# A change to a kernel

A Trainium2 kernel in raw Bass. Each change is traced through the code before it is run; then its result is given, and at the end why.

## The inputs

From the reference program:

~~~python
D_MODEL = 1024
BATCH = 1
SEQ = 2048
DEPTH = 1
MIX_WIDTH = D_MODEL
GROUP_WIDTH = MIX_WIDTH // 4
ATTN_HEADS = 4
ATTN_QK_DIM = GROUP_WIDTH // ATTN_HEADS // 2
ATTN_V_DIM = 2 * ATTN_QK_DIM
Q_BLOCK = 128
CONF_KERNEL = 31
SHORT_KERNEL = 3
POOL_WINDOWS = (2, 4, 8, 16)
POOL_GROUPS = len(POOL_WINDOWS)
POOL_GROUP_DIM = GROUP_WIDTH // POOL_GROUPS
D_FF = 4 * D_MODEL
EPS = 1e-6
N_MOD = 6
A_QK = ATTN_HEADS * 2 * ATTN_QK_DIM
A_V = ATTN_HEADS * ATTN_V_DIM
B_IN = 2 * GROUP_WIDTH
C_IN = 3 * GROUP_WIDTH
D_IN = GROUP_WIDTH
IN_WIDTH = 2 * A_QK + A_V + B_IN + C_IN + D_IN
IN_SPLITS = (A_QK, 2 * A_QK, 2 * A_QK + A_V, 2 * A_QK + A_V + B_IN, 2 * A_QK + A_V + B_IN + C_IN)
kernel_name = 'hybrid_parallel_headgroup_adaln_trunk'
_drawn_inputs = setup_inputs
def setup_inputs(seed: int = 0) -> dict:
    key = jax.random.key(seed)
    ks = jax.random.split(key, 24)
    f32 = jnp.float32
    nrm = lambda k, shape, sd: jax.random.normal(k, shape, f32) * sd
    L = DEPTH
    return {
        'x': nrm(ks[0], (BATCH, SEQ, D_MODEL), 1.0),
        'c': nrm(ks[1], (BATCH, D_MODEL), 1.0),
        'w_ada': nrm(ks[2], (L, D_MODEL, N_MOD * D_MODEL), D_MODEL ** -0.5),
        'b_ada': nrm(ks[3], (L, N_MOD * D_MODEL), 0.02),
        'norm1_g': 1.0 + nrm(ks[4], (L, D_MODEL), 0.02),
        'norm2_g': 1.0 + nrm(ks[5], (L, D_MODEL), 0.02),
        'w_in': nrm(ks[6], (L, D_MODEL, IN_WIDTH), D_MODEL ** -0.5),
        'w_out': nrm(ks[7], (L, MIX_WIDTH, D_MODEL), MIX_WIDTH ** -0.5),
        'q_norm_g': 1.0 + nrm(ks[8], (L, ATTN_QK_DIM), 0.02),
        'k_norm_g': 1.0 + nrm(ks[9], (L, ATTN_QK_DIM), 0.02),
        'lam_params': nrm(ks[10], (L, 4, ATTN_QK_DIM), 0.1),
        'attn_sub_g': 1.0 + nrm(ks[11], (L, ATTN_V_DIM), 0.02),
        'conf_dw_w': nrm(ks[12], (L, CONF_KERNEL, GROUP_WIDTH), CONF_KERNEL ** -0.5),
        'conf_dw_b': nrm(ks[13], (L, GROUP_WIDTH), 0.02),
        'conf_ln_g': 1.0 + nrm(ks[14], (L, GROUP_WIDTH), 0.02),
        'conf_ln_b': nrm(ks[15], (L, GROUP_WIDTH), 0.02),
        'short_conv_w': nrm(ks[16], (L, SHORT_KERNEL, GROUP_WIDTH), SHORT_KERNEL ** -0.5),
        'pool_w': nrm(ks[17], (L, POOL_GROUPS, POOL_GROUP_DIM, POOL_GROUP_DIM), POOL_GROUP_DIM ** -0.5),
        'pool_scale': 1.0 + nrm(ks[18], (L, GROUP_WIDTH), 0.1),
        'w_ff1': nrm(ks[19], (L, D_MODEL, D_FF), D_MODEL ** -0.5),
        'w_ff2': nrm(ks[20], (L, D_FF, D_MODEL), D_FF ** -0.5),
    }
def setup_inputs(seed=0):
    import zlib
    import numpy as np
    out = dict(_drawn_inputs(seed))
    spreads = {}
    factors = {'norm1_g': 3.268,
     'norm2_g': 14.17,
     'q_norm_g': 23.894,
     'k_norm_g': 22.683,
     'lam_params': 8.0,
     'attn_sub_g': 64.0,
     'conf_dw_b': 64.0,
     'conf_ln_g': 64.0,
     'conf_ln_b': 64.0,
     'pool_scale': 8.0}
    for name, (base, spread) in spreads.items():
        noise = np.random.default_rng([zlib.crc32(name.encode()), seed]).standard_normal(out[name].shape)
        drawn = base * np.exp(spread * noise) if base else spread * noise
        out[name] = __import__('jax').numpy.asarray(drawn.astype(out[name].dtype))
    for name, factor in factors.items():
        out[name] = (out[name] * factor).astype(out[name].dtype)
    return out
~~~

## The kernel

This version passes the check below. Parts that the changes do not touch are left out, as marked.

~~~python
from contextlib import ExitStack
import concourse.bass as bass
from concourse import mybir
F32 = mybir.dt.float32
F32R = mybir.dt.float32r
ALU = mybir.AluOpType
ACT = mybir.ActivationFunctionType
AX = mybir.AxisListType
P = 128
SEQ = 2048
D = 1024
DC = D // P
NT = SEQ // P
HALF = SEQ // 2
HT = HALF // P
BLK = 512
NB = HALF // BLK
GW = 256
GC = GW // P
D_FF = 4 * D
HEADS, QKD, VD = 4, 32, 64
MAPS = 2 * HEADS
# ... lines 23 to 25 left out
TAPS = 31
STAPS = 3
# ... lines 28 to 34 stand in the diff
KC_OUT = 4
FG = D_FF // GW
C_ITEMS = KC_OUT + 2 * FG
BROADCASTS = 10
R_C, R_B, R_N1, R_N2 = 0, 8, 56, 64
R_DWB, R_LNG, R_LNB, R_PSC, R_END1 = 72, 74, 76, 78, 80
# ... lines 41 to 54 stand in the diff
    out = [("stack", u // HEADS + 1, u % HEADS)] if u // HEADS + 1 < NT else []
    return out + [("att", j, f) for j in range(NT // 4) for f in range(GC) if u == 16 * j + 21 + f]
FILLS = [("stack", 0, f) for f in range(4)] + [x for u in range(STEPS) for x in fills_of(u)]
FILL_NO = {x: n for n, x in enumerate(FILLS)}
# ... lines 59 to 75 left out
def trunk(nc, x, c, w_ada, b_ada, norm1_g, norm2_g, w_in, w_out, q_norm_g, k_norm_g, lam_params,
# ... lines 77 to 79 left out
    with ctx:
        KB = 1024
        base = 16512
        def sb(name, kb, shape, dt=F32):
            return nc.alloc_sbuf_tensor_at("sb_" + name, shape, dt, offset=base + int(kb * KB))
# ... lines 85 to 91 left out
        ones_mean = sb("ones_mean", 1.5, [P, P])
        pool_blk = sb("pool_blk", 2, [P, GC, P])
        col1 = sb("col1", 3, [P, R_END1])
        col2 = sb("col2", 3.375, [P, R_END2])
# ... lines 96 to 99 left out
        silu_c = sb("silu_c", 5.125, [P, DC])
        gain1 = sb("gain1", 5.1875, [P, DC])
        shift1 = sb("shift1", 5.25, [P, DC])
        gain2 = sb("gain2", 5.3125, [P, DC])
        shift2 = sb("shift2", 5.375, [P, DC])
# ... lines 105 to 108 left out
        diag_sum = sb("diag_sum", 5.8125, [P, 2 * DC])
        eps_col, lam_neg = small[:, 0:1], small[:, 1:2]
        gate_row = sb("gate_row", 6, [P, 2, D])
# ... lines 112 to 116 left out
        gated = sb("gated", 126, [P, GC, HALF])
        acc = sb("acc", 134, [P, GC, HALF])
        at = 150
        x_in = [sb(f"x_in{s}", at + 4 * s, [P, D]) for s in range(2)]
        h_tmp = sb("h_tmp", 158, [P, DC, P])
        conf = sb("conf", 162, [P, GC, TAPS - 1 + HALF])
# ... lines 123 to 131 stand in the diff
        win_b = sb("win_b", 189.5, [P, POOL_HALO + BLK])
        ada = sb("ada", 191.75, [P, 2 * D])
        qk_sq = sb("qk_sq", 199.75, [P, BLK])
        qkv_out = [sb(f"qkv_out{s}", 201.75 + 2 * s, [P, BLK]) for s in range(2)]
# ... lines 136 to 162 left out
        psum = ctx.enter_context(nc.psum_tensor("ps", [P, 8, BLK], F32))
        ps_t = psum[:, 0:2, :].rearrange("p a b -> p (a b)").rearrange("p (k t) -> p k t", t=P)
        tab_ld, bc_ld, dve_chain, act_chain, pool_chain = [sem(n) for n in (
            "tab_ld", "bc_ld", "dve_chain", "act_chain", "pool_chain")]
# ... lines 167 to 170 left out
        ada_ld, ada_used = sem("ada_ld"), sem("ada_used")
# ... lines 172 to 179 left out
        proj_ready = sem("proj_ready")
        qsq_ready, qss_ready, qrms_ready, qn_ready = [sem(n) for n in (
            "qsq_ready", "qss_ready", "qrms_ready", "qn_ready")]
        qkv_ready, qkv_st = sem("qkv_ready"), [sem(f"qkv_st{s}") for s in range(2)]
        v_ready, gated_ready, conf_ready, conv_ready, prod_ready, short_ready = [sem(n) for n in (
            "v_ready", "gated_ready", "conf_ready", "conv_ready", "prod_ready", "short_ready")]
        lnd_ready, lnsq_ready, lnsd_ready, lnz_ready, lny_ready, lnsig_ready, lnout_ready = [sem(n) for n in (
            "lnd_ready", "lnsq_ready", "lnsd_ready", "lnz_ready", "lny_ready", "lnsig_ready", "lnout_ready")]
        ud_ready, win_ready, pool_y, halo_saved, poolout_ready = [sem(n) for n in (
            "ud_ready", "win_ready", "pool_y", "halo_saved", "poolout_ready")]
        stage_st, ln_st, mod2_ready = [sem("stage_st0"), sem("stage_st1")], sem("ln_st"), sem("mod2_ready")
# ... lines 191 to 204 left out
            "ff1_mm", "relu_ready", "sq_ready", "uhi_ready", "u_ready")]
        ff2_mm, ff2_read, out_st = [sem(n) for n in ("ff2_mm", "ff2_read", "out_st")]
# ... lines 207 to 213 stand in the diff
            kind, h, a, b = OUTS[o]
            if kind == "qk":
# ... lines 216 to 234 left out
        def used(w):
            h, i = divmod(w, NI)
            if i < 3:
                last = ("v", h, HT - 2, 0) if i == 2 else ("qk", h, HT - 1, 0)
            else:
# ... lines 240 to 248 stand in the diff
            return v_turn(h, t) % 2
        def stores_before_qk(n):
            return qk_turn(n) // 2
        def stores_before_v(h, t):
            return v_turn(h, t) // 2
        def stores_of_stage(n, short):
            return (2 * NB * GC * (n // (NB * GC)) + NB * GC * short + n % (NB * GC)) // 2
# ... lines 256 to 279 left out
        def _(sp):
# ... lines 281 to 300 left out
            def load_w_in(w):
                if w:
                    raw_free(w)
                c0 = ITEMS[w % NI][1]
                sp.dma_start(by_k8(w_raw[:, :]), w_in_v[:, :, c0:c0 + GW]).then_inc(w_ld, 16)
# ... lines 306 to 319 left out
            def load_ada(h, k):
                if h * DC + k:
                    sp.wait_ge(ada_used, h * DC + k)
                gate0, norm0 = (2 + 3 * h) * D, (3 + h) * D
                sp.dma_start(ada[:, 0:D], w_ada_v[:, k, gate0:gate0 + D]).then_inc(ada_ld, 16)
                sp.dma_start(ada[:, D:2 * D], w_ada_v[:, k, norm0:norm0 + D]).then_inc(ada_ld, 16)
            def store_qk(n):
                sp.wait_ge(qk_ready, n + 1)
                s = slot_of_qk(n)
                sp.dma_start(qkv_v[:, n, 0:2 * GW], qkv_out[s][:, :]).then_inc(qkv_st[s], 16)
            def store_v(h, t):
                s = slot_of_v(h, t)
                sp.wait_ge(v_ready, h * HT // 2 + t // 2 + 1)
                sp.dma_start(qkv_v[:, h * HT + t:h * HT + t + 2, 2 * GW:3 * GW],
                             qkv_out[s][:, :].rearrange("p (t d) -> p t d", t=2)).then_inc(qkv_st[s], 16)
            def store_mixer(h, chunk, ready):
                for b in range(NB):
                    for cc in range(GC):
                        n = chan_no(h, cc, b)
                        t0 = h * HALF + b * BLK
                        sp.wait_ge(ready, n + 1)
                        sp.dma_start(mix_v[:, chunk + cc, t0:t0 + BLK], stage[n % 2][:, :]).then_inc(stage_st[n % 2], 16)
# ... lines 342 to 381 stand in the diff
                sp.wait_ge(qkv_st[s], 16 * (NT + NT // 2) // 2)
                sp.wait_ge(stage_st[s], 16 * 4 * NB * GC // 2)
            sp.wait_ge(proj_ready, len(OUTS))
            sp.wait_ge(mod2_ready, 2)
            sp.wait_ge(h_ready, NT)
# ... lines 387 to 463 left out
        def _(pool):
            links = [0]
            def link(ins):
                links[0] += 1
                ins.then_inc(pool_chain, 1)
                pool.wait_ge(pool_chain, links[0])
# ... lines 470 to 487 left out
            def windows(n, cc):
# ... lines 489 to 494 left out
                last = pool.tensor_tensor(out=win_b[:, 3:end], in0=win_a[:, 3:end], in1=win_a[:, 1:end - 2], op=ALU.add)
                if cc:
                    link(last)
                    link(pool.tensor_tensor(out=win_a[:, 7:end], in0=win_b[:, 7:end], in1=win_b[:, 3:end - 4], op=ALU.add))
                    last = pool.tensor_tensor(out=win_b[:, 15:end], in0=win_a[:, 15:end], in1=win_a[:, 7:end - 8], op=ALU.add)
                last.then_inc(win_ready, 1)
            def ln_out(h):
                for b in range(NB):
# ... lines 503 to 509 stand in the diff
                if h:
                    ln_out(0)
                for b in range(NB):
# ... lines 513 to 515 left out
            def split_tail(n, a):
                pool.wait_ge(split_hi, 2 * n + a + 1)
                hi, lo = heads_tails(a)
                src = qk_in[n % 2][:, a, :].rearrange("p (m o d) -> p m o d", o=1, d=QKD).to_broadcast([P, MAPS, 2, QKD])
# ... lines 520 to 531 left out
        def _(act):
# ... lines 533 to 538 left out
            def w_in_head(w):
                w_head(w, w % 3, (w_ld, 16 * (w + 1)), used(w - 3) if w >= 3 else None)
# ... lines 541 to 544 left out
            def modulate(n, tmp, gain, shift):
                act.wait_ge(xt_ready, n + 1)
                if n:
                    act.wait_ge(h_ready, n)
                for k in range(DC):
                    last = A(tmp[:, k, :], ps_t[:, k, :], ACT.Identity, scale=gain[:, k:k + 1], bias=shift[:, k:k + 1])
                last.then_inc(hmod_ready, 1)
            def h_head(n, tmp):
                act.wait_ge(hmod_ready, n + 1)
                t = n % HT
                A(h_hi[:, :, t * P:(t + 1) * P], tmp[:, :, :], ACT.Copy).then_inc(hhi_ready, 1)
# ... lines 556 to 573 left out
            def qk_square(n):
                o = OUT_NO["qk", n // HT, n % HT, 0]
                act.wait_ge(proj_ready, o + 1)
                if n:
                    act.wait_ge(qss_ready, n)
                A(qk_sq[:, :], bank(o), ACT.Square).then_inc(qsq_ready, 1)
                act.wait_ge(qss_ready, n + 1)
# ... lines 581 to 603 stand in the diff
                        o = OUT_NO[kind, h, cc, b]
                        act.wait_ge(proj_ready, o + 1)
                        evacuate(o, cc, b, chan_no(h, cc, b))
            def to_ud(o, cc, b, n):
                if n >= GC:
                    act.wait_ge(halo_saved, n - GC + 1)
                A(ud[:, cc, POOL_HALO:], bank(o), ACT.Copy).then_inc(ud_ready, 1)
            def to_gated(func):
                def evacuate(o, cc, b, n):
                    A(gated[:, cc, b * BLK:(b + 1) * BLK], bank(o), func).then_inc(gated_ready, 1)
                return evacuate
            def to_pool_stage(o, cc, b, n):
# ... lines 616 to 662 stand in the diff
                if a == 0:
                    act.wait_ge(qk_ld[n % 2], 16 * (n // 2 + 1))
                if n:
                    act.wait_ge(x_fill, FILL_NO["stack", n - 1, 2 * a + 1] + 1)
                src = qk_in[n % 2][:, a, :].rearrange("p (m o d) -> p m o d", o=1, d=QKD).to_broadcast([P, MAPS, 2, QKD])
                A(hi, src, ACT.Copy).then_inc(split_hi, 1)
            def read_fill(x):
                kind, i, f = FILLS[x]
                act.wait_ge(x_fill, x + 1)
                if kind == "stack":
                    m0, src = 4 * (f % 2), psum[:, 7, :].rearrange("p (m t) -> p m t", m=4)
                    dst = q_stack[i % 2][:, m0:m0 + 4, :] if f < 2 else k_stack[:, m0:m0 + 4, i * P:(i + 1) * P]
# ... lines 675 to 796 left out
        def _(dve):
            V = nc.vector
            links = [0]
            def mark(ins):
                links[0] += 1
                ins.then_inc(dve_chain, 1)
                return links[0]
            def link(ins):
                dve.wait_ge(dve_chain, mark(ins))
# ... lines 806 to 817 left out
            def h_tail(n, tmp):
                t = n % HT
                dve.wait_ge(hhi_ready, n + 1)
                tok = slice(t * P, (t + 1) * P)
                V.tensor_tensor(out=h_lo[:, :, tok], in0=tmp[:, :, :], in1=f32(h_hi[:, :, tok]),
                                op=ALU.subtract).then_inc(h_ready, 1)
# ... lines 824 to 827 left out
            def w_in_tail(w):
                w_tail(w, w % 3)
# ... lines 830 to 833 left out
            def columns(rows, n, tmp):
                blocks = tmp.rearrange("p (m c) -> p m c", c=P)
                link(V.tensor_tensor(out=blocks, in0=rows.rearrange("p a n -> p (a n)").rearrange("p (m c) -> p m c", c=P),
                                     in1=ident[:, :].rearrange("p (o c) -> p o c", o=1).to_broadcast([P, n, P]), op=ALU.mult))
                link(V.tensor_reduce(out=diag_sum[:, 0:n], in_=blocks, axis=AX.X, op=ALU.add))
# ... lines 839 to 872 left out
            def qk_sums(n):
                dve.wait_ge(qsq_ready, n + 1)
                V.tensor_reduce(out=small[:, 32:48], in_=qk_sq[:, :].rearrange("p (a d) -> p a d", d=QKD),
                                axis=AX.X, op=ALU.add).then_inc(qss_ready, 1)
            def qk_normalise(n):
# ... lines 878 to 880 left out
                if stores_before_qk(n):
                    dve.wait_ge(qkv_st[s], 16 * stores_before_qk(n))
                r = small[:, 64:80].rearrange("p (a o) -> p a o", o=1).to_broadcast([P, 2 * MAPS, QKD])
                V.tensor_tensor(out=qkv_out[s][:, :].rearrange("p (a d) -> p a d", d=QKD),
# ... lines 885 to 922 stand in the diff
                y = pool_in[:, cc, b * BLK:(b + 1) * BLK]
                first = POOL_HALO if h == b == 0 else 0
                for part, win in ((slice(0, 64), win_a), (slice(64, P), win_b)):
# ... lines 926 to 930 left out
                    last = V.scalar_tensor_tensor(out=y[part, first:BLK], in0=win[part, POOL_HALO + first:],
                                                  scalar=inv_win[part, cc:cc + 1], in1=ud[part, cc, POOL_HALO + first:],
                                                  op0=ALU.mult, op1=ALU.subtract)
# ... lines 934 to 940 stand in the diff
                    n = h * HT + t
# ... lines 942 to 1030 stand in the diff
                i, s = u // HEADS, u % 3
                nch = len(sc_chunks(i))
# ... lines 1033 to 1176 left out
        def _(pe):
# ... lines 1178 to 1185 left out
            def transposes(n, src):
                pe.wait_ge(xn_ready, n + 1)
                if n:
                    pe.wait_ge(hmod_ready, n)
                for k in range(DC):
                    ins = nc.tensor.transpose(ps_t[:, k, :], src[:, k * P:(k + 1) * P], ident[:, :])
                ins.then_inc(xt_ready, 1)
# ... lines 1193 to 1195 left out
            nc.tensor.transpose(psum[:, 1, 0:R_END2], table2[:, :], ident[0:R_END2, 0:R_END2]).then_inc(tab_t, 1)
            pe.wait_ge(siluc_ready, 1)
            for k in range(DC):
                pe.wait_ge(ada0_ld[k % 4], 16 * (k // 4 + 1))
                for m in range(4):
                    ins = M(psum[:, 2 + m, :], silu_c[:, k:k + 1].to_broadcast([P, P]), ada_first[k % 4][:, m * BLK:(m + 1) * BLK],
                            start=(k == 0), stop=(k == DC - 1), skip_group_check=True)
                ins.then_inc(ada0_used if k < DC - 1 else mod1_mm, 1)
# ... lines 1204 to 1211 stand in the diff
                return by_k8(part[w % 3][:, :])
            def project_rows(h, t, w, dst):
# ... lines 1214 to 1223 stand in the diff
                        col, tok = slice(cc * P, (cc + 1) * P), slice(b * BLK, (b + 1) * BLK)
                        ins = mm3(bank(o), [(wh[:, k, col], wl[:, k, col], h_hi[:, k, tok], h_lo[:, k, tok])
                                            for k in range(DC)])
                        ins.then_inc(proj_ready, 1)
            def modulation(h, k):
# ... lines 1229 to 1258 stand in the diff
                    free(o)
                    item_ready(w0)
# ... lines 1261 to 1279 stand in the diff
                        free(o)
                        pe.wait_ge(pool_y, chan_no(h, cc, b) + 1)
                        if h == 0 and b == 0 and cc == 0:
# ... lines 1283 to 1294 stand in the diff
            def fill(x):
                kind, i, f = FILLS[x]
                if x:
                    pe.wait_ge(x_read, x)
                if kind == "stack":
                    a = f // 2
                    pe.wait_ge(split_lo, 2 * i + a + 1)
                    src = f32((k_split if a else q_split)[:, :, :, :]).rearrange("p m s d -> p m (s d)")
# ... lines 1303 to 1456 left out
~~~

## The check

Each version is built for the chip and then run in the instruction-level simulator with its race detector on. The run must end, and the outputs must be finite and agree with the reference within bounds. A version can fail by a data race, a semaphore race, a deadlock, NaN or inf, wrong values, a read of memory that it has not written, or a refusal by the build. The simulator fills memory that was never written with NaN and refuses most reads of bytes that still belong to an earlier tile.

## Change 1, to the kernel above

~~~diff
--- before.py
+++ after.py
@@ -28,7 +28,7 @@
 POOL_HALO = 16
 NEG = -1.0e30
 Q0, K0, V0, VAL0, GATE0, BG0, CG0, XC0, UD0 = range(0, 9 * GW, GW)
-ITEMS = [("q", Q0), ("k", K0), ("v", V0), ("ud", UD0), ("gate", GATE0), ("val", VAL0),
+ITEMS = [("q", Q0), ("k", K0), ("v", V0), ("gate", GATE0), ("val", VAL0), ("ud", UD0),
          ("cg", CG0), ("xc", XC0), ("bg", BG0)]
 NI = len(ITEMS)
 ITEM = DC * GW
@@ -41,14 +41,17 @@
 R_DWW, R_SW, R_END2 = 0, 62, 68
 def projections():
     chan = [(b, c) for b in range(NB) for c in range(GC)]
-    ln = lambda h: [("ln", h, b, s) for b in range(NB) for s in (0, 1)]
     out = []
+    def ln(h, b):
+        return [("ln", h, b, s) for s in (0, 1)]
     for h in range(2):
-        out += [("qk", h, t, 0) for t in range(HT)] + [("v", h, t, 0) for t in range(0, HT, 2)]
-        out += ln(0) if h else []
-        for kind in ("ud", "gate", "pool", "val", "cg", "xc", "bg"):
+        for t in range(0, HT, 2):
+            out += [("qk", h, t, 0), ("qk", h, t + 1, 0), ("v", h, t, 0)]
+        for kind in ("gate", "val", "ud", "cg", "pool", "xc", "bg"):
+            if h and kind in ("gate", "val", "bg"):
+                out += {"gate": ln(0, 0), "val": ln(0, 1), "bg": ln(1, 0)}[kind]
             out += [(kind, h, c, b) for b, c in chan]
-    return out + ln(1)
+    return out + ln(1, 1)
 UNITS = NT * HEADS
 STEPS = UNITS + 7
 def fills_of(u):
@@ -123,9 +126,9 @@
         halo2 = sb("halo2", 170.25, [P, GC, 2])
         prod = sb("prod", 170.5, [P, GC, 2 + HALF])
         pool_in = sb("pool_in", 170.5, [P, GC, HALF])
-        ln_sq = sb("ln_sq", 170.5, [P, GC, BLK])
-        ln_sig = sb("ln_sig", 174.5, [P, BLK])
-        ln_rs = sb("ln_rs", 176.5, [P, BLK])
+        ln_sq = [sb(f"ln_sq{h}", k, [P, GC, BLK]) for h, k in enumerate((170.5, 191.75))]
+        ln_sig = [sb(f"ln_sig{h}", k, [P, BLK]) for h, k in enumerate((174.5, 195.75))]
+        ln_rs = [sb(f"ln_rs{h}", k, [P, BLK]) for h, k in enumerate((176.5, 197.75))]
         stage = [sb(f"stage{s}", 179 + 2 * s, [P, BLK]) for s in range(2)]
         ud = sb("ud", 183, [P, GC, POOL_HALO + BLK])
         win_a = sb("win_a", 187.25, [P, POOL_HALO + BLK])
@@ -207,7 +210,7 @@
         OUTS = projections()
         OUT_NO = {o: n for n, o in enumerate(OUTS)}
         def bank(o):
-            return psum[:, 2 + o % 3, :]
+            return psum[:, (2, 3, 4, 7)[o % 4], :]
         def chan_no(h, cc, b):
             return (h * NB + b) * GC + cc
         def released(o):
@@ -240,9 +243,9 @@
                 last = (ITEMS[i][0], h, GC - 1, NB - 1)
             return proj_ready, OUT_NO[last] + 1
         def qk_turn(n):
-            return (n // HT) * (HT + HT // 2) + n % HT
+            return n // 2 * 3 + n % 2
         def v_turn(h, t):
-            return h * (HT + HT // 2) + HT + t // 2
+            return (h * HT + t) // 2 * 3 + 2
         def slot_of_qk(n):
             return qk_turn(n) % 2
         def slot_of_v(h, t):
@@ -342,40 +345,46 @@
             def store_ln(h):
                 sp.wait_ge(lnout_ready, GC * NB * (h + 1))
                 sp.dma_start(mix_v[:, 2:4, h * HALF:(h + 1) * HALF], acc[:, :, :]).then_inc(ln_st, 16)
+            def store_turn(n):
+                store_qk(n)
+                if n % 2:
+                    store_v(n // HT, n % HT - 1)
+            load_w_in(1)
             for h in range(2):
                 w0 = h * NI
                 for t in range(HT):
                     n = h * HT + t
                     if t == 0:
-                        load_w_in(w0 + 1)
-                    if t == 2:
                         load_w_in(w0 + 2)
                     if n + 2 < NT:
                         load_x(n + 2)
-                    if t >= 1:
-                        store_qk(n - 1)
-                load_ada(h, 0)
-                store_qk(h * HT + HT - 1)
-                load_w_in(w0 + 3)
-                for t in range(0, HT, 2):
-                    store_v(h, t)
+                    if t >= 2:
+                        store_turn(n - 2)
+                    if t == 2:
+                        load_w_in(w0 + 3)
+                    if t == 3:
+                        load_ada(h, 0)
+                store_turn(h * HT + HT - 2)
+                load_w_in(w0 + 4)
+                store_turn(h * HT + HT - 1)
                 load_ada(h, 1)
-                load_w_in(w0 + 4)
+                load_w_in(w0 + 5)
+                load_w_in(w0 + 6)
+                load_ada(h, 2)
+                load_ada(h, 3)
                 if h:
                     store_ln(0)
-                load_ada(h, 2)
-                load_w_in(w0 + 5)
-                load_ada(h, 3)
+                load_w_in(w0 + 7)
+                load_ada(h, 4)
+                load_w_in(w0 + 8)
+                load_ada(h, 5)
+                if h == 0:
+                    load_w_in(NI)
+                load_ada(h, 6)
                 store_mixer(h, 6, poolout_ready)
-                load_w_in(w0 + 6)
-                load_ada(h, 4)
-                load_w_in(w0 + 7)
-                load_ada(h, 5)
-                load_w_in(w0 + 8)
-                load_ada(h, 6)
+                load_ada(h, 7)
                 if h == 0:
-                    load_w_in(w0 + NI)
-                load_ada(h, 7)
+                    load_w_in(NI + 1)
                 store_mixer(h, 4, short_ready)
             store_ln(1)
             for s in range(2):
@@ -503,7 +512,7 @@
                     for cc in range(GC):
                         pool.wait_ge(lnsig_ready, chan_no(h, cc, b) + 1)
                         y = acc[:, cc, b * BLK:(b + 1) * BLK]
-                        pool.tensor_tensor(out=y, in0=y, in1=ln_sig[:, :], op=ALU.mult).then_inc(lnout_ready, 1)
+                        pool.tensor_tensor(out=y, in0=y, in1=ln_sig[h][:, :], op=ALU.mult).then_inc(lnout_ready, 1)
             for h in range(2):
                 for t in range(HT):
                     norm_gain(h * HT + t)
@@ -581,23 +590,22 @@
                 if n:
                     act.wait_ge(qn_ready, n)
                 A(small[:, 48:64], small[:, 32:48], ACT.Sqrt, bias=eps_col, scale=1.0 / QKD).then_inc(qrms_ready, 1)
-            def layer_norm(h):
-                for b in range(NB):
-                    m, blk = h * NB + b, slice(b * BLK, (b + 1) * BLK)
-                    act.wait_ge(lnd_ready, m + 1)
-                    A(ln_sq[:, :, :], acc[:, :, blk], ACT.Square).then_inc(lnsq_ready, 1)
-                    o = OUT_NO["ln", h, b, 1]
-                    act.wait_ge(proj_ready, o + 1)
-                    A(ln_rs[:, :], bank(o), ACT.Sqrt, bias=eps_col).then_inc(lnsd_ready, 1)
-                    act.wait_ge(lnz_ready, m + 1)
-                    for cc in range(GC):
-                        y, n = acc[:, cc, blk], GC * m + cc
-                        A(y, y, ACT.Identity, scale=col1[:, R_LNG + cc:R_LNG + cc + 1],
-                          bias=col1[:, R_LNB + cc:R_LNB + cc + 1]).then_inc(lny_ready, 1)
-                        act.wait_ge(lny_ready, n + 1)
-                        if n:
-                            act.wait_ge(lnout_ready, n)
-                        A(ln_sig[:, :], y, ACT.Sigmoid).then_inc(lnsig_ready, 1)
+            def layer_norm(h, b):
+                m, blk = h * NB + b, slice(b * BLK, (b + 1) * BLK)
+                act.wait_ge(lnd_ready, m + 1)
+                A(ln_sq[h][:, :, :], acc[:, :, blk], ACT.Square).then_inc(lnsq_ready, 1)
+                o = OUT_NO["ln", h, b, 1]
+                act.wait_ge(proj_ready, o + 1)
+                A(ln_rs[h][:, :], bank(o), ACT.Sqrt, bias=eps_col).then_inc(lnsd_ready, 1)
+                act.wait_ge(lnz_ready, m + 1)
+                for cc in range(GC):
+                    y, n = acc[:, cc, blk], GC * m + cc
+                    A(y, y, ACT.Identity, scale=col1[:, R_LNG + cc:R_LNG + cc + 1],
+                      bias=col1[:, R_LNB + cc:R_LNB + cc + 1]).then_inc(lny_ready, 1)
+                    act.wait_ge(lny_ready, n + 1)
+                    if n:
+                        act.wait_ge(lnout_ready, n)
+                    A(ln_sig[h][:, :], y, ACT.Sigmoid).then_inc(lnsig_ready, 1)
             def each_block(kind, h, evacuate):
                 for b in range(NB):
                     for cc in range(GC):
@@ -616,47 +624,55 @@
                 if n >= 2:
                     act.wait_ge(stage_st[n % 2], 16 * stores_of_stage(n, False))
                 A(stage[n % 2][:, :], bank(o), ACT.Copy, scale=col1[:, R_PSC + cc:R_PSC + cc + 1]).then_inc(poolout_ready, 1)
+            def copy_v(h, t):
+                o, s = OUT_NO["v", h, t, 0], slot_of_v(h, t)
+                act.wait_ge(proj_ready, o + 1)
+                if stores_before_v(h, t):
+                    act.wait_ge(qkv_st[s], 16 * stores_before_v(h, t))
+                A(qkv_out[s][:, :], bank(o), ACT.Copy).then_inc(v_ready, 1)
             for h in range(2):
                 w0 = h * NI
                 for t in range(HT):
                     n = h * HT + t
+                    if t + 1 < HT:
+                        modulate(n + 1, h_tmp, gain1, shift1)
+                        h_head(n + 1, h_tmp)
                     if n + 2 < NT:
                         rms_root(n + 2)
                     if t:
                         qk_square(n - 1)
-                    if t + 1 < HT:
-                        modulate(n + 1, h_tmp, gain1, shift1)
-                        h_head(n + 1, h_tmp)
-                    if t == 2:
+                    if t >= 2 and t % 2 == 0:
+                        copy_v(h, t - 2)
+                    if t == 0:
                         w_in_head(w0 + 2)
+                w_in_head(w0 + 3)
                 qk_square(h * HT + HT - 1)
-                w_in_head(w0 + 3)
-                for t in range(0, HT, 2):
-                    o, s = OUT_NO["v", h, t, 0], slot_of_v(h, t)
-                    act.wait_ge(proj_ready, o + 1)
-                    act.wait_ge(qkv_st[s], 16 * stores_before_v(h, t))
-                    A(qkv_out[s][:, :], bank(o), ACT.Copy).then_inc(v_ready, 1)
+                copy_v(h, HT - 2)
+                w_in_head(w0 + 4)
                 if h:
-                    layer_norm(0)
-                w_in_head(w0 + 4)
-                each_block("ud", h, to_ud)
+                    layer_norm(0, 0)
                 w_in_head(w0 + 5)
                 if h:
                     act.wait_ge(prod_ready, NB * GC * h)
                 each_block("gate", h, to_gated(ACT.Sigmoid))
+                w_in_head(w0 + 6)
+                if h:
+                    layer_norm(0, 1)
+                w_in_head(w0 + 7)
+                each_block("ud", h, to_ud)
+                w_in_head(w0 + 8)
+                act.wait_ge(conf_ready, NB * GC * (h + 1))
+                each_block("cg", h, to_gated(ACT.Copy))
                 each_block("pool", h, to_pool_stage)
-                w_in_head(w0 + 6)
-                act.wait_ge(conf_ready, NB * GC * (h + 1))
-                w_in_head(w0 + 7)
-                each_block("cg", h, to_gated(ACT.Copy))
-                w_in_head(w0 + 8)
                 if h == 0:
                     w_in_head(NI)
+                    w_in_head(NI + 1)
                     modulate(HT, h_tmp, gain1, shift1)
                     act.wait_ge(*used(NI - 1))
                     h_head(HT, h_tmp)
-                    w_in_head(NI + 1)
-            layer_norm(1)
+                else:
+                    layer_norm(1, 0)
+            layer_norm(1, 1)
             act.wait_ge(proj_ready, len(OUTS))
             def split_head(n, a):
                 hi, lo = heads_tails(a)
@@ -885,38 +901,40 @@
                                 in0=bank(OUT_NO["qk", n // HT, n % HT, 0]).rearrange("p (a d) -> p a d", d=QKD),
                                 in1=r, op=ALU.mult).then_inc(qn_ready, 1)
             def conv_taps(h):
-                marks = []
-                for j in range(TAPS):
-                    for cc in range(GC):
-                        w, src, dst = col2[:, R_DWW + GC * j + cc:R_DWW + GC * j + cc + 1], conf[:, cc, j:j + HALF], acc[:, cc, :]
-                        if j == 0:
-                            if h and cc == 0:
-                                dve.wait_ge(ln_st, 16)
-                            ins = V.tensor_scalar(dst, src, w, col1[:, R_DWB + cc:R_DWB + cc + 1], ALU.mult, ALU.add)
-                        else:
-                            dve.wait_ge(dve_chain, marks[-GC])
-                            ins = V.scalar_tensor_tensor(out=dst, in0=src, scalar=w, in1=dst, op0=ALU.mult, op1=ALU.add)
-                        if j == TAPS - 1 and cc == GC - 1:
-                            ins.then_inc(conv_ready, 1)
-                        else:
-                            marks.append(mark(ins))
-                        yield
-                dve.wait_ge(conv_ready, h + 1)
+                for b in range(NB):
+                    marks = []
+                    dve.wait_ge(conf_ready, NB * GC * h + GC * (b + 1))
+                    for j in range(TAPS):
+                        for cc in range(GC):
+                            w = col2[:, R_DWW + GC * j + cc:R_DWW + GC * j + cc + 1]
+                            src, dst = conf[:, cc, b * BLK + j:b * BLK + j + BLK], acc[:, cc, b * BLK:(b + 1) * BLK]
+                            if j == 0:
+                                if h and b == 0 and cc == 0:
+                                    dve.wait_ge(ln_st, 16)
+                                ins = V.tensor_scalar(dst, src, w, col1[:, R_DWB + cc:R_DWB + cc + 1], ALU.mult, ALU.add)
+                            else:
+                                dve.wait_ge(dve_chain, marks[-GC])
+                                ins = V.scalar_tensor_tensor(out=dst, in0=src, scalar=w, in1=dst, op0=ALU.mult, op1=ALU.add)
+                            if j == TAPS - 1 and cc == GC - 1:
+                                ins.then_inc(conv_ready, 1)
+                            else:
+                                marks.append(mark(ins))
+                            yield
+                dve.wait_ge(conv_ready, NB * (h + 1))
                 link(V.tensor_copy(conf[:, :, 0:TAPS - 1], conf[:, :, HALF:HALF + TAPS - 1]))
             def pump(taps, n):
                 for _ in range(n):
                     next(taps, None)
-            def layer_norm(h):
-                for b in range(NB):
-                    blk = slice(b * BLK, (b + 1) * BLK)
-                    o = OUT_NO["ln", h, b, 0]
-                    dve.wait_ge(proj_ready, o + 1)
-                    V.tensor_tensor(out=acc[:, 0, blk], in0=acc[:, 0, blk], in1=bank(o), op=ALU.subtract)
-                    V.tensor_tensor(out=acc[:, 1, blk], in0=acc[:, 1, blk], in1=bank(o), op=ALU.subtract).then_inc(lnd_ready, 1)
-                    dve.wait_ge(lnsd_ready, h * NB + b + 1)
-                    link(V.reciprocal(ln_rs[:, :], ln_rs[:, :]))
-                    V.tensor_tensor(out=acc[:, 0, blk], in0=acc[:, 0, blk], in1=ln_rs[:, :], op=ALU.mult)
-                    V.tensor_tensor(out=acc[:, 1, blk], in0=acc[:, 1, blk], in1=ln_rs[:, :], op=ALU.mult).then_inc(lnz_ready, 1)
+            def layer_norm(h, b):
+                blk = slice(b * BLK, (b + 1) * BLK)
+                o = OUT_NO["ln", h, b, 0]
+                dve.wait_ge(proj_ready, o + 1)
+                V.tensor_tensor(out=acc[:, 0, blk], in0=acc[:, 0, blk], in1=bank(o), op=ALU.subtract)
+                V.tensor_tensor(out=acc[:, 1, blk], in0=acc[:, 1, blk], in1=bank(o), op=ALU.subtract).then_inc(lnd_ready, 1)
+                dve.wait_ge(lnsd_ready, h * NB + b + 1)
+                link(V.reciprocal(ln_rs[h][:, :], ln_rs[h][:, :]))
+                V.tensor_tensor(out=acc[:, 0, blk], in0=acc[:, 0, blk], in1=ln_rs[h][:, :], op=ALU.mult)
+                V.tensor_tensor(out=acc[:, 1, blk], in0=acc[:, 1, blk], in1=ln_rs[h][:, :], op=ALU.mult).then_inc(lnz_ready, 1)
             def pooled(h, cc, b):
                 n = chan_no(h, cc, b)
                 dve.wait_ge(win_ready, n + 1)
@@ -934,7 +952,40 @@
                 last.then_inc(pool_y, 1)
                 dve.wait_ge(pool_y, n + 1)
                 V.tensor_copy(ud[:, cc, 0:POOL_HALO], ud[:, cc, BLK:BLK + POOL_HALO]).then_inc(halo_saved, 1)
+            def in_prod(h, cc, b):
+                o = OUT_NO["xc", h, cc, b]
+                dve.wait_ge(proj_ready, o + 1)
+                dve.wait_ge(gated_ready, (2 * h + 1) * NB * GC + GC * b + cc + 1)
+                V.tensor_tensor(out=prod[:, cc, STAPS - 1 + b * BLK:STAPS - 1 + (b + 1) * BLK], in0=bank(o),
+                                in1=gated[:, cc, b * BLK:(b + 1) * BLK], op=ALU.mult).then_inc(prod_ready, 1)
+            def short(h, cc, b):
+                n = chan_no(h, cc, b)
+                y = stage[n % 2][:, :]
+                dve.wait_ge(stage_st[n % 2], 16 * stores_of_stage(n, True))
+                for j in range(STAPS):
+                    w = col2[:, R_SW + GC * j + cc:R_SW + GC * j + cc + 1]
+                    src = prod[:, cc, b * BLK + j:b * BLK + j + BLK]
+                    if j == 0:
+                        link(V.tensor_scalar(y, src, w, None, ALU.mult))
+                    else:
+                        link(V.scalar_tensor_tensor(out=y, in0=src, scalar=w, in1=y, op0=ALU.mult, op1=ALU.add))
+                o = OUT_NO["bg", h, cc, b]
+                dve.wait_ge(proj_ready, o + 1)
+                V.tensor_tensor(out=y, in0=y, in1=bank(o), op=ALU.mult).then_inc(short_ready, 1)
+            def read_modulation(h):
+                dve.wait_ge(ada_used, DC * (h + 1))
+                V.tensor_tensor(out=gate_row[:, h, :], in0=gate_row[:, h, :],
+                                in1=psum[:, 5:7, :].rearrange("p a n -> p (a n)"), op=ALU.add)
+                columns(psum[:, 0:2, :], DC, h_tmp[:, :, :].rearrange("p k t -> p (k t)"))
+                r = R_B + (3 + h) * DC
+                if h == 0:
+                    V.tensor_tensor(out=shift2[:, :], in0=diag_sum[:, 0:DC], in1=col1[:, r:r + DC], op=ALU.add).then_inc(mod2_ready, 1)
+                else:
+                    link(V.tensor_tensor(out=gain2[:, :], in0=diag_sum[:, 0:DC], in1=col1[:, r:r + DC], op=ALU.add))
+                    V.scalar_tensor_tensor(out=gain2[:, :], in0=gain2[:, :], scalar=1.0, in1=col1[:, R_N2:R_DWB],
+                                           op0=ALU.add, op1=ALU.mult).then_inc(mod2_ready, 1)
             taps = iter(())
+            blocks = [(cc, b) for b in range(NB) for cc in range(GC)]
             for h in range(2):
                 w0 = h * NI
                 for t in range(HT):
@@ -942,89 +993,66 @@
                     if n + 2 < NT:
                         dve.wait_ge(x_ld[n % 2], 16 * ((n + 2) // 2 + 1))
                         mean_square(n + 2, x_in[n % 2])
-                    if t:
-                        qk_sums(n - 1)
+                    if t + 1 < HT:
+                        h_tail(n + 1, h_tmp)
                     if n + 2 < NT:
                         normalise(n + 2, x_in[n % 2][:, :], x_in[n % 2][:, :])
                     if t:
+                        qk_sums(n - 1)
                         qk_normalise(n - 1)
-                    if t + 1 < HT:
-                        h_tail(n + 1, h_tmp)
-                    if t == 2:
+                    if t == 0:
                         w_in_tail(w0 + 2)
                     pump(taps, 2)
+                w_in_tail(w0 + 3)
                 qk_sums(h * HT + HT - 1)
                 qk_normalise(h * HT + HT - 1)
-                w_in_tail(w0 + 3)
-                pump(taps, 3 * TAPS)
+                w_in_tail(w0 + 4)
+                pump(taps, 9 * TAPS)
                 if h:
-                    layer_norm(0)
-                w_in_tail(w0 + 4)
-                for b in range(NB):
-                    for cc in range(GC):
-                        pooled(h, cc, b)
+                    layer_norm(0, 0)
                 w_in_tail(w0 + 5)
-                for b in range(NB):
-                    if b == 1:
-                        w_in_tail(w0 + 6)
-                    for cc in range(GC):
-                        blk = slice(b * BLK, (b + 1) * BLK)
-                        o = OUT_NO["val", h, cc, b]
-                        dve.wait_ge(proj_ready, o + 1)
-                        dve.wait_ge(gated_ready, 2 * h * NB * GC + GC * b + cc + 1)
-                        V.tensor_tensor(out=conf[:, cc, TAPS - 1 + b * BLK:TAPS - 1 + (b + 1) * BLK], in0=bank(o),
-                                        in1=gated[:, cc, blk], op=ALU.mult).then_inc(conf_ready, 1)
-                dve.wait_ge(conf_ready, NB * GC * (h + 1))
-                taps = conv_taps(h)
-                pump(taps, 2)
+                w_in_tail(w0 + 6)
+                if h:
+                    layer_norm(0, 1)
+                for cc, b in blocks:
+                    blk = slice(b * BLK, (b + 1) * BLK)
+                    o = OUT_NO["val", h, cc, b]
+                    dve.wait_ge(proj_ready, o + 1)
+                    dve.wait_ge(gated_ready, 2 * h * NB * GC + GC * b + cc + 1)
+                    V.tensor_tensor(out=conf[:, cc, TAPS - 1 + b * BLK:TAPS - 1 + (b + 1) * BLK], in0=bank(o),
+                                    in1=gated[:, cc, blk], op=ALU.mult).then_inc(conf_ready, 1)
+                    if (cc, b) == (GC - 1, 0):
+                        taps = conv_taps(h)
+                    if b or cc == GC - 1:
+                        pump(taps, 6)
                 w_in_tail(w0 + 7)
-                pump(taps, 16)
+                pump(taps, 24)
+                w_in_tail(w0 + 8)
+                for cc, b in blocks:
+                    pooled(h, cc, b)
+                    pump(taps, 5)
                 dve.wait_ge(proj_ready, OUT_NO["pool", h, GC - 1, NB - 1] + 1)
                 link(V.tensor_copy(prod[:, :, 0:STAPS - 1], halo2[:, :, :]))
-                w_in_tail(w0 + 8)
-                for b in range(NB):
-                    for cc in range(GC):
-                        blk = slice(b * BLK, (b + 1) * BLK)
-                        o = OUT_NO["xc", h, cc, b]
-                        dve.wait_ge(proj_ready, o + 1)
-                        dve.wait_ge(gated_ready, (2 * h + 1) * NB * GC + GC * b + cc + 1)
-                        V.tensor_tensor(out=prod[:, cc, STAPS - 1 + b * BLK:STAPS - 1 + (b + 1) * BLK], in0=bank(o),
-                                        in1=gated[:, cc, blk], op=ALU.mult).then_inc(prod_ready, 1)
-                        pump(taps, 4)
+                for cc, b in blocks:
+                    in_prod(h, cc, b)
+                    if h == 0 and cc == b == 0:
+                        w_in_tail(NI)
+                    pump(taps, 7)
                 dve.wait_ge(prod_ready, NB * GC * (h + 1))
+                read_modulation(h)
+                if h:
+                    layer_norm(1, 0)
+                for cc, b in blocks:
+                    short(h, cc, b)
+                    if h == 0 and cc == b == 0:
+                        w_in_tail(NI + 1)
+                    if h or (cc, b) != blocks[-1]:
+                        pump(taps, 5)
                 if h == 0:
-                    w_in_tail(NI)
-                for b in range(NB):
-                    for cc in range(GC):
-                        n = chan_no(h, cc, b)
-                        y = stage[n % 2][:, :]
-                        dve.wait_ge(stage_st[n % 2], 16 * stores_of_stage(n, True))
-                        for j in range(STAPS):
-                            w = col2[:, R_SW + GC * j + cc:R_SW + GC * j + cc + 1]
-                            src = prod[:, cc, b * BLK + j:b * BLK + j + BLK]
-                            if j == 0:
-                                link(V.tensor_scalar(y, src, w, None, ALU.mult))
-                            else:
-                                link(V.scalar_tensor_tensor(out=y, in0=src, scalar=w, in1=y, op0=ALU.mult, op1=ALU.add))
-                        o = OUT_NO["bg", h, cc, b]
-                        dve.wait_ge(proj_ready, o + 1)
-                        V.tensor_tensor(out=y, in0=y, in1=bank(o), op=ALU.mult).then_inc(short_ready, 1)
-                        pump(taps, 4)
-                link(V.tensor_copy(halo2[:, :, :], prod[:, :, HALF:HALF + STAPS - 1]))
-                dve.wait_ge(ada_used, DC * (h + 1))
-                V.tensor_tensor(out=gate_row[:, h, :], in0=gate_row[:, h, :],
-                                in1=psum[:, 5:7, :].rearrange("p a n -> p (a n)"), op=ALU.add)
-                r = R_B + (3 + h) * DC
-                if h == 0:
-                    V.tensor_tensor(out=shift2[:, :], in0=psum[:, 7, 0:DC], in1=col1[:, r:r + DC], op=ALU.add).then_inc(mod2_ready, 1)
                     h_tail(HT, h_tmp)
-                    w_in_tail(NI + 1)
-                else:
-                    link(V.tensor_tensor(out=gain2[:, :], in0=psum[:, 7, 0:DC], in1=col1[:, r:r + DC], op=ALU.add))
-                    V.scalar_tensor_tensor(out=gain2[:, :], in0=gain2[:, :], scalar=1.0, in1=col1[:, R_N2:R_DWB],
-                                           op0=ALU.add, op1=ALU.mult).then_inc(mod2_ready, 1)
-            pump(taps, 3 * TAPS)
-            layer_norm(1)
+                    link(V.tensor_copy(halo2[:, :, :], prod[:, :, HALF:HALF + STAPS - 1]))
+            pump(taps, 9 * TAPS)
+            layer_norm(1, 1)
             dve.wait_ge(proj_ready, len(OUTS))
             dve.wait_ge(ln_st, 32)
             def read_scores(u):
@@ -1204,8 +1232,8 @@
             pe.wait_ge(tab_col, 2)
             transposes(0, x_in[0])
             def free(o):
-                if o >= 3:
-                    pe.wait_ge(*released(o - 3))
+                if o >= 4:
+                    pe.wait_ge(*released(o - 4))
             def item_ready(w):
                 pe.wait_ge(wlo_ready, w + 1)
             def w8(w, part):
@@ -1214,10 +1242,12 @@
                 tok = slice(t * P, (t + 1) * P)
                 wh, wl = w8(w, w_hi), w8(w, w_lo)
                 return mm3(dst, [(h_hi[:, k, tok], h_lo[:, k, tok], wh[:, k, :], wl[:, k, :]) for k in range(DC)])
-            def project_cols(kind, h, w):
+            def project_cols(kind, h, w, middle=lambda: None):
                 item_ready(w)
                 wh, wl = w8(w, w_hi), w8(w, w_lo)
                 for b in range(NB):
+                    if b:
+                        middle()
                     for cc in range(GC):
                         o = OUT_NO[kind, h, cc, b]
                         free(o)
@@ -1229,30 +1259,34 @@
                 pe.wait_ge(ada_ld, 32 * (h * DC + k + 1))
                 if h and k == 0:
                     pe.wait_ge(mod2_ready, 1)
-                for n in range(2):
-                    M(psum[:, 5 + n, :], silu_c[:, k:k + 1].to_broadcast([P, P]), ada[:, n * BLK:(n + 1) * BLK],
-                      start=(k == 0), stop=(k == DC - 1), skip_group_check=True)
-                for m in range(DC):
-                    ins = M(psum[:, 7, m:m + 1], ada[:, D + m * P:D + (m + 1) * P], silu_c[:, k:k + 1],
-                            start=(k == 0 and m == 0), stop=(k == DC - 1), skip_group_check=True)
+                for n, to in enumerate((5, 6, 0, 1)):
+                    ins = M(psum[:, to, :], silu_c[:, k:k + 1].to_broadcast([P, P]), ada[:, n * BLK:(n + 1) * BLK],
+                            start=(k == 0), stop=(k == DC - 1), skip_group_check=True)
                 ins.then_inc(ada_used, 1)
-            def layer_norm(h):
-                pe.wait_ge(conv_ready, h + 1)
-                for b in range(NB):
-                    for s in (0, 1):
-                        o = OUT_NO["ln", h, b, s]
-                        free(o)
-                        if s:
-                            pe.wait_ge(lnsq_ready, h * NB + b + 1)
-                        for cc in range(GC):
-                            src = ln_sq[:, cc, :] if s else acc[:, cc, b * BLK:(b + 1) * BLK]
-                            ins = M(bank(o), ones_mean[:, :], src, start=(cc == 0), stop=(cc == GC - 1))
-                        ins.then_inc(proj_ready, 1)
+            def layer_norm(h, b):
+                pe.wait_ge(conv_ready, h * NB + b + 1)
+                for s in (0, 1):
+                    o = OUT_NO["ln", h, b, s]
+                    free(o)
+                    if s:
+                        pe.wait_ge(lnsq_ready, h * NB + b + 1)
+                    for cc in range(GC):
+                        src = ln_sq[h][:, cc, :] if s else acc[:, cc, b * BLK:(b + 1) * BLK]
+                        ins = M(bank(o), ones_mean[:, :], src, start=(cc == 0), stop=(cc == GC - 1))
+                    ins.then_inc(proj_ready, 1)
+            def project_v(h, t):
+                o = OUT_NO["v", h, t // 2 * 2, 0]
+                if t % 2 == 0:
+                    free(o)
+                return project_rows(h, t, h * NI + 2, bank(o)[:, t % 2 * GW:(t % 2 + 1) * GW])
+            def next_tile():
+                pe.wait_ge(mod2_ready, 1)
+                transposes(HT, x_in[HT % 2])
             for h in range(2):
                 w0 = h * NI
                 for t in range(HT):
                     n = h * HT + t
-                    if n + 1 < NT:
+                    if t + 1 < HT:
                         transposes(n + 1, x_in[(n + 1) % 2])
                     o = OUT_NO["qk", h, t, 0]
                     pe.wait_ge(h_ready, n + 1)
@@ -1261,19 +1295,26 @@
                     project_rows(h, t, w0, bank(o)[:, 0:GW])
                     item_ready(w0 + 1)
                     project_rows(h, t, w0 + 1, bank(o)[:, GW:2 * GW]).then_inc(proj_ready, 1)
-                item_ready(w0 + 2)
-                for t in range(0, HT, 2):
-                    o = OUT_NO["v", h, t, 0]
-                    free(o)
-                    project_rows(h, t, w0 + 2, bank(o)[:, 0:GW])
-                    project_rows(h, t + 1, w0 + 2, bank(o)[:, GW:2 * GW]).then_inc(proj_ready, 1)
+                    if t == 1:
+                        item_ready(w0 + 2)
+                        project_v(h, 0)
+                    if t:
+                        ins = project_v(h, t)
+                        if t % 2:
+                            ins.then_inc(proj_ready, 1)
                 modulation(h, 0)
                 if h:
-                    layer_norm(0)
-                project_cols("ud", h, w0 + 3)
-                modulation(h, 1)
-                project_cols("gate", h, w0 + 4)
+                    layer_norm(0, 0)
+                project_cols("gate", h, w0 + 3, lambda: modulation(h, 1))
                 modulation(h, 2)
+                if h:
+                    layer_norm(0, 1)
+                project_cols("val", h, w0 + 4)
+                modulation(h, 3)
+                project_cols("ud", h, w0 + 5)
+                modulation(h, 4)
+                project_cols("cg", h, w0 + 6)
+                modulation(h, 5)
                 for b in range(NB):
                     for cc in range(GC):
                         o = OUT_NO["pool", h, cc, b]
@@ -1283,12 +1324,13 @@
                             pe.wait_ge(bc_ld, 16 * BROADCASTS)
                         M(bank(o), pool_blk[:, cc, :], pool_in[:, cc, b * BLK:(b + 1) * BLK],
                           start=True, stop=True).then_inc(proj_ready, 1)
-                modulation(h, 3)
-                for k, (kind, i) in enumerate((("val", 5), ("cg", 6), ("xc", 7), ("bg", 8))):
-                    project_cols(kind, h, w0 + i)
-                    modulation(h, 4 + k)
-            layer_norm(1)
-            for o in range(len(OUTS) - 3, len(OUTS)):
+                project_cols("xc", h, w0 + 7, lambda: modulation(h, 6))
+                modulation(h, 7)
+                if h:
+                    layer_norm(1, 0)
+                project_cols("bg", h, w0 + 8, (lambda: None) if h else next_tile)
+            layer_norm(1, 1)
+            for o in range(len(OUTS) - 4, len(OUTS)):
                 pe.wait_ge(*released(o))
             pe.wait_ge(mod2_ready, 2)
             pe.wait_ge(hmod_ready, NT)
~~~

### Trace

1. Hunks in order.
- `ITEMS`: weight order becomes q,k,v,gate,val,ud,cg,xc,bg.
- `projections`: v is interleaved with qk, the kinds are reordered, and ln is split per b.
- `ln_sq/ln_sig/ln_rs`: one set per h, the second at 191.75, 195.75 and 197.75 KiB, which is the range of `ada`.
- `bank(o)`: banks 2,3,4,7 in a ring of four.
- `qk_turn/v_turn`: three turns per pair of tiles.
- SP: loads and stores reordered.
- Pool: `ln_sig[h]`.
- ACT: `layer_norm(h, b)`, `copy_v`, new order of heads and blocks.
- DVE: `conv_taps` per b, `layer_norm(h, b)`, helper functions, `columns` on banks 0 and 1, new order of tails and pumps.
- PE: `free` over four, `middle`, modulation into banks 5,6,0,1, `project_v`, `next_tile`, new order.

2. Ring at the start. For h=0, OUTS is qk0=0, qk1=1, v0=2, qk2=3, qk3=4, v2=5, qk4=6, qk5=7, v4=8, qk6=9, qk7=10, v6=11. Banks are 2,3,4,7,2,... At o=4, `free` waits for `released(0)`, the reader of qk0. At o=9 it waits for v2's copy, which ACT issues at t=4. At o=11 it waits for qk5's read, done by DVE at t=6. The old modulation column output in bank 7 is gone, so the ring owns the bank in this phase. This closes.

3. Do the qkv_out slots and store counts hold? Turns: qk0=0 (slot 0), qk1=1 (slot 1), v0=2 (slot 0, one store before it), qk2=3 (slot 1, one store before), qk3=4 (slot 0, two before), v2=5 (slot 1, two before). SP stores qk0 then qk1 then v0, in turn order. `copy_v(0, 0)` on ACT at t=2 needs 16 on `qkv_st[0]`. SP issues `store_turn(0)` at t=2, after `load_x(4)`, whose tile has to be released by the use of tile 2. ACT runs `modulate(3)` first and PE has `transposes(3)` ahead of projection 2, so nothing loops. The final totals stay at 12 stores per slot. This closes.

4. Is the weight pipeline live over the qk phase? ACT runs `w_in_head(2)` at t=0 and DVE runs `w_in_tail(2)` at t=0. SP loads item 3 at t=2. `w_in_head(3)` waits for `used(0)`, the last qk (o=10). PE reaches that with `h_ready` 8, which comes from `modulate(7)` at t=6 and DVE's `h_tail(7)` at t=6. DVE then does tail 3, qk 7, tail 4. ACT does head 3, square 7, `copy_v(0, 6)`, head 4. Each DVE item has its ACT partner ahead of it, so the orders agree.

5. Banks 0 and 1. `modulation(0, 0)` writes them with `start`. PE has already waited for `h_ready` 8, so `modulate(7)` has read `ps_t`. Transposes stop at t=6 because of `if t + 1 < HT`. `next_tile` waits for `mod2_ready` 1, after `columns(psum[:, 0:2, :]...)` has read the sums. For h=1, `modulation` waits for the same value at k=0, after the transposes of tile 15 have been consumed. This closes.

6. Gate and val at h=0. ACT runs head 5, the gate evacuations, heads 6 and 7. DVE runs tails 5 and 6, then the val products, then tail 7. Head 7 waits for `used(4)`, the last val (GC-1, NB-1), which does not need head 7: DVE reads each val bank without needing head 7. Head 6 waits for `used(3)`, the last gate. Both closed.

7. `conv_taps(0)` starts after block (1,0). It waits for `conf_ready` 2, and its reads reach column 30+512=542 of `conf`, exactly what `b=0` has written plus the halo. Pumps: 6+6+6=18, then 24 makes 42, still below the 62 steps of b=0. This closes.

8. The ud phase, where two engines have to alternate. ACT's program is:
`w_in_head(w0 + 7)`
`each_block("ud", h, to_ud)`
`w_in_head(w0 + 8)`
DVE's program is:
`w_in_tail(w0 + 7)`
`pump(taps, 24)`
`w_in_tail(w0 + 8)`
`for cc, b in blocks: pooled(h, cc, b)`
Question: can all four ud blocks be evacuated before any `pooled`? `to_ud` has `if n >= GC: act.wait_ge(halo_saved, n - GC + 1)`. The `ud` tile holds only `POOL_HALO + BLK` columns per cc, so the second block must wait. By hand, h=0: n=0 (b=0, cc=0) no wait; n=1 (b=0, cc=1) no wait; n=2 (b=1, cc=0) waits for `halo_saved >= 1`.

9. Who increments `halo_saved`? The line is the last of `pooled`: `V.tensor_copy(ud[:, cc, 0:POOL_HALO], ...).then_inc(halo_saved, 1)`. It is DVE's, and its first call comes after `w_in_tail(8)`. For h=0 the count is 0 when ACT reaches n=2.

10. Can `w_in_tail(8)` finish without `w_in_head(8)`? The body of `w_tail` is left out. The low part is the difference between the raw weight and the high part that the head writes, as the printed `h_tail` waits for `hhi_ready` before subtracting `f32(h_hi...)`. The tail therefore depends on the head of the same item. Head 8 stands behind the whole ud block on ACT, and slot 8%3=2 still holds item 5, which is ud itself, so head 8 also waits for `used(5)`. No alternative producer of the high part of item 8 is printed. The Trainium skill's architecture overview gives each engine its own instruction stream, with semaphores as the only synchronization, so neither stream passes its wait.

11. The cycle: ACT at ud n=2 waits for `halo_saved` 1; DVE has to complete `w_in_tail(8)` to reach `pooled(0, 0, 0)`; that tail waits for head 8, which ACT issues after ud n=2 and n=3. The earlier order was ACT head 4, ud, head 5 against DVE tail 4, pooled, tail 5, which alternated correctly. The new order places the tail of the following item before `pooled`. Timing does not matter.

12. Could another engine break it? Pool increments `win_ready` only, PE increments `proj_ready`, and SP can at most land item 8 in `w_raw`. None touches `halo_saved` or writes the high part. The cycle stands.

13. Remaining places. `ln_*[1]` lies over `ada`. Its first use is `layer_norm(1, 0)`, which PE issues after `modulation(1, 7)` and DVE after `read_modulation(1)` with its wait for `ada_used` 16, so that closes. `ln_*[0]` overlaps `prod` and `pool_in` only in h=1, before `pooled(1, ...)`. At the end of h=0 the heads 9 and 10 pair with DVE's tails after the first `in_prod` and the first `short`; both close, but they lie beyond the stop.

14. Weighing. Steps 2 to 7 find no race or wrong count ahead of the ud phase of h=0. The cycle of steps 8 to 11 is met on every schedule and in the first half, so a hang is forecast. The wait inside `w_tail` is unseen, but the data dependence demands it.

Verdict before the run: it deadlocks (chance of passing: 3 in 100).

### Result

The version deadlocked.

~~~text
DeadlockException: Deadlock detected!
simulate(): machine quiescent with 57 timeline(s) still parked — deadlock:
  core 0 I-1126: parked on SemWait { wait: SyncWait { sync_type: semaphore, id: 159, ant_name: Some("halo_saved"), wait_mode: sem_ge_imm, wait_value: Some(1), wait_reg: None }, receive_overhead_ns: 8 }
  core 0 I-269: parked on SemWait { wait: SyncWait { sync_type: semaphore, id: 133, ant_name: Some("whi_ready"), wait_mode: sem_ge_imm, wait_value: Some(9), wait_reg: None }, receive_overhead_ns: 0 }
  core 0 I-3492: parked on SemWait { wait: SyncWait { sync_type: semaphore, id: 133, ant_name: Some("whi_ready"), wait_mode: sem_ge_imm, wait_value: Some(9), wait_reg: None }, receive_overhead_ns: 7 }
[cut]
~~~

## Trying a fix

Steps 8 to 11 found this fault: I-1126 parked on `halo_saved` at 1 is ACT's third ud block, and `whi_ready` at 9 is the high part of item 8 that `w_in_tail(w0 + 8)` wants. The tail has to follow `pooled`. The message is cut.

~~~diff
--- before.py
+++ after.py
@@ -1028,8 +1028,8 @@
                 w_in_tail(w0 + 7)
                 pump(taps, 24)
-                w_in_tail(w0 + 8)
                 for cc, b in blocks:
                     pooled(h, cc, b)
                     pump(taps, 5)
+                w_in_tail(w0 + 8)
                 dve.wait_ge(proj_ready, OUT_NO["pool", h, GC - 1, NB - 1] + 1)
                 link(V.tensor_copy(prod[:, :, 0:STAPS - 1], halo2[:, :, :]))
~~~

`pooled` now frees ACT's ud blocks, ACT reaches head 8, and DVE then does tail 8. That tail still precedes the wait for the last pool output, so SP can land item `NI` and reach the pool stores that ACT's stage slots need. Pump counts do not change. The risk is a race or a false count beyond the old stop, in the layer norm buffers, bank reuse or left-out `released`, which the hang hid. Chance of passing: 82 in 100.

The patched version passed the check.

The run confirms that moving the tail behind the `pooled` loop cures the cycle, and that the rest, not run on a chip, passes with it. By the printed waits the tail could also stand after the second `pooled` call, when `halo_saved` is 2 and ACT can finish its ud blocks. What `w_in_tail` waits for, and what SP waits for before landing item `NI`, rested on left-out lines.

## Why change 1 failed

The rule comes from the code: a bounded buffer's consumer may not stand behind work that its blocked producer issues later. Before the change, the tail of the item after next stood behind the `pooled` loop, as its head stood behind the ud evacuations. The Trainium skill's hang-debugging page names unsatisfiable semaphore waits as a cause of hangs, so a chip would hang too (not run).

The trace in hindsight. The forecast was right, by the real cause; steps 8 to 11 decided it.

Step 12 is false in "Pool increments `win_ready` only": Pool also increments `pool_chain` and `lnout_ready`. Neither is `halo_saved`, so the cycle stands.

Recounted and correct: the ring indices up to 11, 12 stores per slot, 18 + 24 = 42 of 62 tap steps, and `ada_used` 16.

Step 10 rested on the left-out body of `w_tail`. The message supports it, and the patched version's pass bears it out.

To carry over. When weight preparation and block processing are reordered on two engines, check that the consumer freeing a small carried buffer (here `pooled` for `ud`) is not placed behind a wait for something the producer issues only after all its blocks.
